# A change to a kernel

A Trainium2 kernel in raw Bass. Each change is traced through the code before it is run; then its result is given, and at the end why.

## The inputs

From the reference program:

~~~python
D_MODEL = 1024
BATCH = 1
SEQ = 512
DEPTH = 2
DEC_BATCH = 8
DEC_SEQ = 1
PAST_LEN = 2048
PAGE_SIZE = 128
N_MIXERS = 2
N_GMLP = (DEPTH + 1) // 2
N_ATT = DEPTH // 2
CHUNK = 128
GMLP_WIDTH = 2 * D_MODEL
GMLP_GROUPS = 8
GMLP_GROUP_DIM = GMLP_WIDTH // GMLP_GROUPS
N_HEADS = 16
HEAD_DIM = D_MODEL // N_HEADS
N_KV_HEADS = 4
GROUP = N_HEADS // N_KV_HEADS
IDX_HEADS = 8
IDX_DIM = 64
TOPK_MAX = 256
Q_BLOCK = 128
ROPE_THETA = 10000.0
IDX_SCALE = (IDX_DIM ** -0.5) * (IDX_HEADS ** -0.5)
ATT_SIZES = (N_HEADS * HEAD_DIM, N_KV_HEADS * HEAD_DIM, N_KV_HEADS * HEAD_DIM,
             IDX_HEADS * IDX_DIM, IDX_DIM, IDX_HEADS)
ATT_PROJ = sum(ATT_SIZES)
PEER_HEADS = 8
N_KEYS = 128
N_EXPERTS = N_KEYS * N_KEYS
PEER_TOPK = 16
PEER_KEY_DIM = 256
PEER_HALF = PEER_KEY_DIM // 2
PEER_BLOCK = 128
EPS = 1e-6
kernel_name = "gmlp_dsa_peer_hybrid_step"
~~~

The reference program's inputs, by name, type and shape:

~~~text
x_prompt: float32 [1, 512, 1024]
x_sample: float32 [8, 1, 1024]
cache_k: float32 [1, 160, 128, 4, 64]
cache_v: float32 [1, 160, 128, 4, 64]
cache_idx_k: float32 [1, 160, 128, 64]
page_table: int32 [8, 16]
norm_mix_g: float32 [2, 1024]
norm_ffn_g: float32 [2, 1024]
gmlp_w_in: float32 [1, 1024, 4096]
gmlp_v_g: float32 [1, 2048]
gmlp_w_s: float32 [1, 8, 128, 128]
gmlp_b_s: float32 [1, 8, 128]
gmlp_w_out: float32 [1, 2048, 1024]
att_w_in: float32 [1, 1024, 2120]
att_q_norm_g: float32 [1, 64]
att_k_norm_g: float32 [1, 64]
att_idx_k_norm_g: float32 [1, 64]
att_w_out: float32 [1, 1024, 1024]
peer_w_q: float32 [2, 1024, 2048]
peer_sub_k1: float32 [2, 128, 128]
peer_sub_k2: float32 [2, 128, 128]
peer_u: float32 [2, 16384, 1024]
peer_v: float32 [2, 16384, 1024]
~~~

## The kernel

This version passes the check below. Parts that the changes do not touch are left out, as marked.

~~~python
import math
from contextlib import ExitStack
import numpy as np
import concourse.bass as bass
from concourse import mybir
F32 = mybir.dt.float32
F32R = mybir.dt.float32r
BF16 = mybir.dt.bfloat16
U32 = mybir.dt.uint32
I32 = mybir.dt.int32
ALU = mybir.AluOpType
ACT = mybir.ActivationFunctionType
AX = mybir.AxisListType.X
P = 128
D = 1024
KC = D // P
TP, TS = 512, 8
T = TP + TS
HT = T // 2
NB = 5
# ... lines 21 to 25 left out
NHEAD, NKV, HD, IH = 16, 4, 64, 8
# ... lines 27 to 34 left out
NDOT = NGR * TOPK
# ... lines 36 to 40 left out
RB = 4
# ... lines 42 to 60 left out
        self.at = 0
    def up(self, by=1):
        self.at = self.at + by
# ... lines 64 to 69 left out
PAST, PAGES, NPOOL = 2048, 16, 160
SK = PAST + 1
UNIT = 4
NU = PAGES // UNIT
UK = UNIT * P
IDX_SCALE = (HD ** -0.5) * (IH ** -0.5)
KEEP_P, KEEP_S = 128, 256
LANES = P // TS
ITEMS = 4 * NHEAD
# ... lines 79 to 84 stand in the diff
    es = ExitStack()
    with es:
        def sem(name):
            return es.enter_context(nc.semaphore(name))
        START = 16512
        def at(name, shape, dt, offset):
            assert offset + int(np.prod(shape[1:])) * mybir.dt.size(dt) <= 212800, (name, offset)
            return nc.alloc_sbuf_tensor_at(name, shape, dt, offset=START + offset)
# ... lines 93 to 113 left out
        ms_at = place[0]
# ... lines 115 to 119 left out
        def region(start=None):
            p = [top if start is None else start]
            def take(name, shape, dt=F32):
                t = at(name, shape, dt, p[0])
                p[0] += (int(np.prod(shape[1:])) * mybir.dt.size(dt) + 31) // 32 * 32
                take.end = p[0]
                return t
            take.end = p[0]
            return take
        take = region()
# ... lines 130 to 148 left out
        take = region()
# ... lines 150 to 187 left out
        rows = [take(f"rows{r}", [P, D]) for r in range(RB)]
# ... lines 189 to 201 left out
        take = region()
# ... lines 203 to 209 left out
        take = region(gates_at)
        abuf[1], gbuf[1] = take("abuf1", [P, GRP, ND]), take("gbuf1", [P, NG, GRP, TG])
        assert take.end <= gates_end
        take = region()
# ... lines 214 to 219 left out
        v_tok = take("v_tok", [P, NB, 2 * P])
        qA = take("qA", [P, 8, T])
# ... lines 222 to 242 left out
        prob = [again_take(f"prob{r}", [P, 512]) for r in range(2)]
        prob += [at(f"prob{2 + r}", [P, 512], F32, qi_at + r * 2048) for r in range(2)]
        probT = [again_take(f"probT{r}", [P, 4, P]) for r in range(2)]
        o_tok = again_take("o_tok", [P, D])
        oS_tok = at("oS_tok", [P, 4 * P], F32, qi_at + 2 * 2048)
        pT_s = again_take("pT_s", [P, PAGES, P])
        take = region(max(after_tiles, again_take.end))
        relu = prob
        idxs = take("idxs", [P, 4, 512])
# ... lines 252 to 256 left out
        lanes = take("lanes", [P, 11], U32)
        lane_step = take("lane_step", [P, 3])
        lane_sum = take("lane_sum", [P, P])
        digit = take("digit", [P, 1], U32)
        bits = take("bits", [P, 1], U32)
        trial = take("trial", [P, 1], U32)
        flip = take("flip", [P, 1], U32)
        limit = take("limit", [P, 1], U32)
# ... lines 265 to 268 left out
        knew = take("knew", [P, 2, TS])
        pnew = take("pnew", [P, TS])
        pnewT = take("pnewT", [TS, P])
# ... lines 272 to 280 stand in the diff
        behind = h_take("behind", [P, SK])
        wiB = h_take("wiB", [HD, TS, LANES])
        passed = h_take("passed", [P, SK], BF16)
        tied = at("tied", [P, SK], F32, h_at)
# ... lines 285 to 290 stand in the diff
        raw_loaded = [sem(f"raw_loaded{r}") for r in range(4)]
        hi_done, lo_done, slab_done = sem("hi_done"), sem("lo_done"), sem("slab_done")
        acc_free_dve, acc_free_act = sem("acc_free_dve"), sem("acc_free_act")
# ... lines 294 to 322 left out
        att_loaded, sqh_done, traw_done = sem("att_loaded"), sem("sqh_done"), sem("traw_done")
        hs_done, hs_taken, rot_done = sem("hs_done"), sem("hs_taken"), sem("rot_done")
        rms_h_done, rope_done = sem("rms_h_done"), sem("rope_done")
        qM_ready, sel_ready = sem("qM_ready"), sem("sel_ready")
        prep_done, prep_taken = sem("prep_done"), sem("prep_taken")
# ... lines 328 to 333 stand in the diff
        log_done, log_taken, nmx_done = sem("log_done"), sem("log_taken"), sem("nmx_done")
        exp_done, ptr_done, pT_done, pv_done = sem("exp_done"), sem("ptr_done"), sem("pT_done"), sem("pv_done")
        o_done, oT_done, oT_hi, oT_lo = sem("o_done"), sem("oT_done"), sem("oT_hi"), sem("oT_lo")
# ... lines 337 to 339 left out
        s_ptr_done, s_pT_done = sem("s_ptr_done"), sem("s_pT_done")
# ... lines 341 to 343 left out
        dest = {"ki": lambda j: kiT[:], "wi": lambda j: wiT[:], "qi": lambda j: qiT[:, j, :],
                "k": lambda j: kT2[:, j, :], "v": lambda j: vA[:, j, :], "q": lambda j: qA[:, j, :]}
# ... lines 346 to 361 left out
                at_slab += [SLAB0[b] + ROUTE_SLABS[b] + r] * n
        at_slab += [NK + i for i in range(NDOT)]
# ... lines 364 to 370 stand in the diff
                sp.dma_start(raw[r][:], a["slabs"][n].rearrange("p (c m) -> p c m", c=KC)).then_inc(
                    raw_loaded[r], 16)
            sp.dma_start(x[:], a["xT"]).then_inc(x_loaded, 16)
            for r in range(4):
                load(r, r)
            def next_load(q, r):
                sp.wait_ge(slab_done, q * 4 + (r - 3))
                load(q * 4 + r, r)
            def loads(first, last):
                with sp.Fori(first // 4, last // 4, 1) as q:
                    for r in range(4):
                        next_load(q, r)
            def peer_loads(l, last):
# ... lines 384 to 386 left out
                def step(q, r):
                    next_load(q + (q0 + 1), r)
                    n = q * 4 + r
                    sp.wait_ge(acc_free_act, n + (l * NK + 3))
                    sp.dma_start(act_d[l][n], gelu[:, r % 2, :]).then_inc(act_stored[r % 2], 16)
                def steps(count):
                    with sp.Fori(done[0] // 4, (done[0] + count) // 4, 1) as q:
# ... lines 394 to 396 left out
                def store_gates(chunk, cpar, taken):
                    sp.wait_ge(gate_taken, taken)
                    sp.dma_start(gate_d[l][chunk], gout[cpar][:]).then_inc(gate_stored[cpar], 16)
                for b in range(NDB):
                    steps(ROUTE_SLABS[b])
                    if b == 0:
                        sp.wait_ge(route_done, l * NDB + 1)
                        sp.dma_start(route_d[l], route[0:D0]).then_inc(route_stored, 16)
                        sp.wait_ge(route_stored, 16 * (l + 1))
# ... lines 406 to 411 left out
                    with sp.Fori(q1, q1 + STEPS_OF[b] // 4, 1) as q:
                        for r in range(4):
                            step(q, r)
                            if r % 2:
                                half = q * 4 + (STEP0[b] - 4 * q1 + r + H0)
                                store_gates(q * 2 + (STEP0[b] // 2 - 2 * q1 + r // 2), r // 2, half * 2 + 4)
# ... lines 418 to 420 left out
            def page(b, u, j):
                return sp.value_load(table[0:1, bass.ds(b * PAGES + u * UNIT + j, 1)], min_val=0, max_val=NPOOL - 1)
            loads(4, BASE["s0"] + 4)
            def load_unit(u, b):
                sp.wait_ge(unit_used, u * TS + (b + 1))
                for j in range(UNIT):
                    sp.dma_start(unit[b % 4][:, j, :], a["ck"][bass.ds(page(b, u, j), 1)].squeeze(0)).then_inc(
                        unit_loaded[b % 4], 16)
            peer_loads(0, min(stop_slab, BASE["ao"]))
            if layers == 2:
                sp.wait_ge(att_loaded, 16 * N_ATT)
# ... lines 432 to 434 left out
                load_unit(0, 4)
                load_unit(0, 6)
# ... lines 437 to 448 stand in the diff
        def _(pe):
            def slab(n, r, par, m_hi, m_lo, start=True, stop=True, free=None, made=None):
# ... lines 451 to 454 left out
                for c in range(KC):
                    if made is not None:
                        made(c)
                    for w, m in ((w_hi[r], m_hi), (w_hi[r], m_lo), (w_lo[r], m_hi)):
                        for half in range(2):
                            last = pe.matmul(acc[:, par, half, 0:HT], w[:, c, :],
                                             m(c)[:, half * HT:(half + 1) * HT],
# ... lines 462 to 464 left out
            def dense(n, r, par, m_hi, m_lo, free, made=None):
# ... lines 466 to 468 left out
                for c in range(KC):
                    for w, m in ((w_hi[r], m_hi), (w_hi[r], m_lo), (w_lo[r], m_hi)):
                        last = pe.matmul(acc[:, 0, par, 0:ND], w[:, c, :], m(c),
# ... lines 472 to 548 left out
            def peer(l):
# ... lines 550 to 555 left out
                def s_only(count):
                    end = done[0] + count
# ... lines 558 to 569 left out
                def gates(half, par):
                    pe.wait_ge(hot_done, half + 1)
                    for q in range(2):
                        pe.wait_ge(gate_taken, half * 2 + q + 1)
# ... lines 574 to 652 left out
            def attention():
# ... lines 654 to 676 left out
                pe.wait_ge(att_loaded, 16 * N_ATT)
# ... lines 678 to 689 left out
                def index_of(i):
                    b, h = 1 + i // IH, i % IH
                    p0 = (h % 2) * HD
                    if i >= 2:
                        pe.wait_ge(relu_done, i - 1)
                    pe.matmul(acc[:, 0, i % 2, 0:(b + 1) * P], qiT[p0:p0 + HD, h // 2, b * P:(b + 1) * P],
                              kiT[p0:p0 + HD, 0:(b + 1) * P], start=True, stop=True).then_inc(idx_done, 1)
                pe.wait_ge(qM_ready, 1)
                for k in range(STEPS):
# ... lines 699 to 706 left out
                    pe.wait_ge(unit_loaded[r], 16 * UNIT * (2 * u + b // 4 + 1))
                    for half in range(2):
                        rows = slice(half * HD, (half + 1) * HD)
# ... lines 710 to 717 left out
                    last.then_inc(unit_used, 1)
                pe.wait_ge(s_relu_done, 2 * (NU - 1))
                pe.wait_ge(s_log_taken, NU - 1)
# ... lines 721 to 726 left out
                last.then_inc(s_new_done, 1)
                for u in range(NU + 1):
                    n = UK if u < NU else 1
                    pe.wait_ge(s_relu_done, 2 * NU + 1)
# ... lines 731 to 734 left out
                pe.wait_ge(s_log_taken, NU + 1)
                pe.wait_ge(relu_done, 3 * IH)
                for j in range(2):
                    for b, (t0, w) in enumerate(BLOCK):
                        bank = misc[0:w, 2 + j, b * P:(b + 1) * P] if b < 4 else acc[0:w, 0, 0, j * P:(j + 1) * P]
                        last = pe.transpose(bank, vA[:, j, t0:t0 + w], ident[:])
                last.then_inc(prep_done, 1)
                pe.wait_ge(s_score_taken, NU + 1)
# ... lines 743 to 747 left out
                for k in range(NU):
                    if k >= 2:
                        pe.wait_ge(s_pT_done, k - 1)
                    for j in range(UNIT):
                        g = k * UNIT + j
                        last = pe.transpose(misc[:, 2 + k % 2, j * P:(j + 1) * P], logits[:, g * P:(g + 1) * P], ident[:])
# ... lines 754 to 780 stand in the diff
                    pe.wait_ge(exp_done, i + 1)
                    if i >= 2:
                        pe.wait_ge(pT_done, i - 1)
                    if b and h in (1, 2):
                        pe.wait_ge(oT_lo, 2 * b)
                    for k in range(b + 1):
                        last = pe.transpose(acc[:, 1, i % 2, k * P:(k + 1) * P], prob[i % 4][:, k * P:(k + 1) * P],
                                            ident[:])
                    last.then_inc(ptr_done, 1)
                def pv(i):
                    b, h = divmod(i, NHEAD)
                    pe.wait_ge(pT_done, i + 1)
# ... lines 793 to 799 stand in the diff
                    pe.wait_ge(o_done, NHEAD * (b + 1))
                    pe.wait_ge(pT_done, min(NHEAD * (b + 1) + 1, ITEMS))
                    for k in range(8):
                        last = pe.transpose(acc[:, 1, k // 4, (k % 4) * P:(k % 4 + 1) * P], o_tok[:, k * P:(k + 1) * P],
# ... lines 804 to 820 stand in the diff
                last.then_inc(oS_turned, 1)
                pe.wait_ge(oT_lo, 8)
                pe.wait_ge(oS_done, 2)
# ... lines 824 to 834 left out
        def _(act):
# ... lines 836 to 861 left out
            act.dma_start(vgain[:], a["vgain"].partition_broadcast(P)).then_inc(loaded, 16)
            act.dma_start(mbias[:].rearrange("p g t -> p (g t)"), a["mbias"].partition_broadcast(P)).then_inc(loaded, 16)
# ... lines 864 to 926 left out
            def peer(l):
# ... lines 928 to 931 left out
                def s_step(q, r):
# ... lines 933 to 937 left out
                    act.activation(gelu[:, par, :], acc[:, 0, par, 0:ND], ACT.Gelu_apprx_tanh).then_inc(acc_free_act, 1)
# ... lines 939 to 943 left out
                def take_gates(half, cpar, hpar, w=HG):
                    for q in range(2):
                        act.wait_ge(gate_mm, half * 2 + q + 1)
# ... lines 947 to 972 left out
                for b, (t0, w) in enumerate(BLOCK[:NDB]):
# ... lines 974 to 1003 left out
                    with act.Fori(q1, q1 + STEPS_OF[b] // 4, 1) as q:
                        for r in range(4):
# ... lines 1006 to 1009 left out
                            half = q * 4 + (C0 * 2 - 4 * q1 + r + H0)
# ... lines 1011 to 1047 left out
            def attention():
# ... lines 1049 to 1058 left out
                def page(b, u, j):
                    return act.value_load(table[0:1, b * PAGES + u * UNIT + j:b * PAGES + u * UNIT + j + 1], min_val=0,
                                          max_val=NPOOL - 1)
                def load_unit(k):
                    u, b = divmod(k, TS)
                    act.wait_ge(unit_used, k + 1)
                    for j in range(UNIT):
                        act.dma_start(unit[b % 4][:, j, :], a["ck"][bass.ds(page(b, u, j), 1)].squeeze(0)).then_inc(
# ... lines 1067 to 1082 left out
                def take_products(u, n):
                    if u < NU:
                        keys = relu_s[:, u * UK:u * UK + n].rearrange("p (j h x) -> p j h x", j=UNIT, h=2)
                        act.activation(keys[:, :, 0], acc[0:HD, 1, u % 2, 0:UK // 2].rearrange(
                            "p (j x) -> p j x", j=UNIT), ACT.Relu).then_inc(s_relu_done, 1)
                        act.activation(keys[:, :, 1], misc[0:HD, u % 2, 0:UK // 2].rearrange(
                            "p (j x) -> p j x", j=UNIT), ACT.Relu).then_inc(s_relu_done, 1)
                    else:
                        act.activation(relu_s[:, PAST:SK], acc[0:HD, 1, 0, 0:n], ACT.Relu).then_inc(s_relu_done, 1)
# ... lines 1092 to 1094 left out
                act.dma_start(behind[:], a["behind"].partition_broadcast(P)).then_inc(behind_loaded, 16)
                for k in range(STEPS):
                    if k < IH:
                        for i in range(3 * k, 3 * k + 3):
# ... lines 1099 to 1102 left out
                            act.activation(relu[i % 2][:, 0:n], acc[:, 0, i % 2, 0:n], ACT.Relu).then_inc(relu_done, 1)
                    if k % TS == TS - 1:
                        act.wait_ge(unit_used, 4 + k + 1)
# ... lines 1106 to 1108 left out
                act.wait_ge(s_new_done, 1)
# ... lines 1110 to 1180 left out
        def _(dve):
# ... lines 1182 to 1263 left out
            def q_tiles(l):
                with dve.Fori(0, HTN // 2, 1) as i:
                    for r in range(2):
                        dve.wait_ge(slab_done, i * 2 + (BASE[f"q{l}"] + r + 1))
                        dve.tensor_copy(halves(qT[:, bass.ds(i * 2 + r, 1), :].squeeze(1)),
                                        acc[:, r, :, 0:HT]).then_inc(acc_free_dve, 1)
# ... lines 1270 to 1287 left out
            def chosen(w, heads, values, scratch, kv, ki, kf, sums, sums2, tv, tp, td, rw, rwf, place, pick, out,
# ... lines 1289 to 1294 left out
                for lo, hi, n, first in ((0, EDGE, TOPK, 0), (EDGE, TOPK, EDGE, EDGE * TOPK)):
                    each = [w, heads, hi - lo, n]
                    dve.tensor_tensor(sums[0:w, :, first:first + (hi - lo) * n].rearrange("p h (a b) -> p h a b", b=n),
                                      best[:, 0, :, lo:hi].unsqueeze(3).to_broadcast(each),
                                      best[:, 1, :, 0:n].unsqueeze(2).to_broadcast(each), ALU.add).then_inc(
# ... lines 1300 to 1315 left out
                dve.scalar_tensor_tensor(rwf[0:w, 0], rwf[0:w, 3], float(-TOPK), rwf[0:w, 2], ALU.mult,
                                         ALU.add).then_inc(dve_step, step.up())
                dve.scalar_tensor_tensor(rwf[0:w, 1], rwf[0:w, 3], float(-EDGE), rwf[0:w, 2], ALU.mult,
                                         ALU.add).then_inc(dve_step, step.up())
# ... lines 1320 to 1326 left out
                for k in range(TOPK):
                    to = flat(pick[0:w] if k else out[0:w, 0:2])
                    dve.scalar_tensor_tensor(to, flat(place[0:w]), float(k), kf[0:w, :, k:k + 1].to_broadcast(both),
                                             ALU.is_equal, ALU.mult).then_inc(dve_step, step.up())
                    dve.wait_ge(dve_step, step.at)
                    if k:
                        dve.tensor_tensor(out[0:w, 0:2], pick[0:w], out[0:w, 0:2], ALU.add).then_inc(dve_step, step.up())
# ... lines 1334 to 1337 left out
            def shares(w, heads, out, total):
                dve.tensor_reduce(total[0:w, 0], out[0:w, 2], AX, ALU.add).then_inc(dve_step, step.up())
# ... lines 1340 to 1359 left out
            def sample_routing(l):
# ... lines 1361 to 1363 left out
                dve.scalar_tensor_tensor(expertS[0:SR], routeS[0:SR, 0, 0], float(NK), routeS[0:SR, 1, 0], ALU.mult,
                                         ALU.add).then_inc(expertS_done, 1)
            def group_rows(l, g):
# ... lines 1367 to 1370 left out
                dve.tensor_tensor(hS[:, :, 0:PH * w].rearrange("p c (h t) -> p c h t", h=PH),
                                  h_hi[:, :, t0:t0 + w].bitcast(F32).unsqueeze(2).to_broadcast(each),
                                  h_lo[:, :, t0:t0 + w].bitcast(F32).unsqueeze(2).to_broadcast(each),
                                  ALU.add).then_inc(hS_done, 1)
            def dot(l, i):
# ... lines 1376 to 1382 left out
                dve.tensor_tensor_reduce(out=row, in0=acc[0:n, 1], in1=row, scale=1.0, scalar=0.0, op0=ALU.mult,
                                         op1=ALU.add, accum_out=dots[0:n, g, k:k + 1]).then_inc(rows_used, 1)
                if k == 2 and g + 1 < NGR:
                    group_rows(l, g + 1)
            def value(l, i):
# ... lines 1388 to 1395 left out
                if k == 0:
                    dve.tensor_scalar(v_sum, row, weights[0:n, g, 0:1], None, ALU.mult).then_inc(rows_used, 1)
                else:
                    dve.wait_ge(rows_used, u)
                    dve.scalar_tensor_tensor(v_sum, row, weights[0:n, g, k:k + 1], v_sum, ALU.mult, ALU.add).then_inc(
                        rows_used, 1)
            def group_add(l, g):
                dve.wait_ge(s_y_done, l * NGR + g + 1)
                t0, w = ((g - 1) * TG, TG) if g else (TP, TS)
                dve.tensor_tensor(x[:, :, t0:t0 + w], x[:, :, t0:t0 + w],
                                  misc[:, 2, 0:KC * w].rearrange("p (c t) -> p c t", c=KC), ALU.add).then_inc(
                    s_y_added, 1)
            def one_hots(half, t0, par, first):
                if not first:
                    dve.wait_ge(gate_mm, half * 2 - 2)
# ... lines 1411 to 1416 left out
            def peer(l):
# ... lines 1418 to 1431 left out
                for b in range(NDB):
# ... lines 1433 to 1439 left out
                    if b == 1:
                        dve.wait_ge(routeP_loaded, 16 * 3 * PH * (l + 1))
                        dve.scalar_tensor_tensor(expertP[:], routeP[:, :, 0], float(NK), routeP[:, :, 1], ALU.mult,
                                                 ALU.add).then_inc(expertP_done, 1)
# ... lines 1444 to 1450 left out
                    for r in range(STEPS_OF[b]):
                        for _ in range(STEP_DOTS[b > 0][r]):
                            next_dot()
                        half = H0 + STEP0[b] + r
# ... lines 1455 to 1457 left out
                def weigh(j, c):
# ... lines 1459 to 1464 left out
                    dve.tensor_tensor(abuf[par][:, c, :].rearrange("p (n t) -> p n t", t=TG),
                                      abuf[par][:, c, :].rearrange("p (n t) -> p n t", t=TG),
                                      gbuf[par][:, :, c, :], ALU.mult).then_inc(y_mult, 1)
# ... lines 1468 to 1479 left out
                dve.tensor_tensor(weights[0:SR, 0], dots[0:SR, 0], routeS[0:SR, 2, 0], ALU.mult).then_inc(
                    weights_done, 1)
                dve.tensor_tensor(weights[:, 1:NGR], dots[:, 1:NGR], routeP[:, :, 2], ALU.mult).then_inc(weights_done, 1)
# ... lines 1483 to 1487 left out
                for n in range(NK):
# ... lines 1489 to 1502 left out
                    dve.tensor_tensor(x[:, c, D0:TP], x[:, c, D0:TP], acc[:, 0, c % 2, 0:ND],
                                      ALU.add).then_inc(acc_free_dve, 1)
            def attention():
                base = BASE["att"]
                n_norm, n_rot = [0], [0]
                dve.wait_ge(att_loaded, 16 * N_ATT)
# ... lines 1509 to 1514 left out
                def after(s):
# ... lines 1516 to 1519 left out
                    if kind in NORMED:
                        dve.wait_ge(hs_done, n_norm[0] + 1)
                        dve.tensor_scalar(halves(ms_h[:]), misc[:, 0:2, 0:HT], 1.0 / HD, EPS, ALU.mult,
                                          ALU.add).then_inc(hs_taken, 1)
                    n = n_rot[0]
                    dve.wait_ge(rot_done, n + 1)
                    dve.tensor_tensor(halves(rb[:]), acc[:, par, :, 0:HT], halves(sinT[:]), ALU.mult).then_inc(
# ... lines 1527 to 1529 left out
                    if kind in NORMED:
                        dve.tensor_tensor(ra[n % 2][:], ra[n % 2][:], rb[:], ALU.add).then_inc(ra_used, 1)
# ... lines 1532 to 1535 left out
                    else:
                        dve.tensor_tensor(dest[kind](j), ra[n % 2][:], rb[:], ALU.add).then_inc(ra_used, 1)
# ... lines 1538 to 1541 left out
                for s in range(20):
# ... lines 1543 to 1545 left out
                    src = acc[:, par, :, 0:HT]
                    if kind in NORMED:
                        g = NORMED[kind]
                        dve.tensor_scalar(halves(traw[par][:]), src, again[:, g:g + 1], None, ALU.mult).then_inc(
# ... lines 1550 to 1558 left out
                    if kind not in ROPED:
                        dve.tensor_copy(halves(dest[kind](j)), src).then_inc(acc_free_dve, 1)
                        dve.wait_ge(acc_free_dve, DVE_TILES["att"] + s + 3)
# ... lines 1562 to 1567 stand in the diff
                for half in range(2):
                    for odd in range(2):
                        dve.tensor_copy(qi_rows[half * HD:(half + 1) * HD, :, odd:8:2],
                                        qiT[odd * HD:(odd + 1) * HD, :, TP:T].rearrange("d i b -> d b i")).then_inc(
                            dve_step, step.up())
                for h in range(NHEAD):
                    p, kk, odd = h // 8, h // 4 % 2, h % 2
                    dve.tensor_copy(diag(qM[:, p, :], P + 16)[kk * HD:(kk + 1) * HD, :, h],
                                    qA[odd * HD:(odd + 1) * HD, h // 2, TP:T]).then_inc(dve_step, step.up())
# ... lines 1577 to 1583 left out
                dve.tensor_scalar(wi_tok[:].rearrange("p b h -> p (b h)"), misc[:, 2, 0:4 * IH], IDX_SCALE, None,
                                  ALU.mult).then_inc(dve_step, step.up())
                shape = [HD, TS, LANES]
                dve.scalar_tensor_tensor(wiB[:], misc[0:HD, 3, 0:TS].unsqueeze(2).to_broadcast(shape), IDX_SCALE,
                                         e64[:].unsqueeze(2).to_broadcast(shape), ALU.mult, ALU.mult).then_inc(
# ... lines 1589 to 1599 left out
                def search():
# ... lines 1601 to 1603 left out
                    dve.wait_ge(s_score_taken, NU + 1)
# ... lines 1605 to 1619 left out
                    dve.scalar_tensor_tensor(tied[:], score[:], cutoff[:, 0:1], behind[:], ALU.is_equal,
                                             ALU.mult).then_inc(dve_step, step.up())
# ... lines 1622 to 1633 left out
                for i in range(3 * IH):
# ... lines 1635 to 1637 left out
                    if h:
                        dve.wait_ge(idx_added, i)
                        dve.scalar_tensor_tensor(idxs[:, b, 0:n], relu[i % 2][:, 0:n], wi_tok[:, b, h:h + 1],
                                                 idxs[:, b, 0:n], ALU.mult, ALU.add).then_inc(idx_added, 1)
                    else:
                        dve.tensor_scalar(idxs[:, b, 0:n], relu[i % 2][:, 0:n], wi_tok[:, b, h:h + 1], None,
                                          ALU.mult).then_inc(idx_added, 1)
                dve.wait_ge(idx_added, 3 * IH)
                for b in range(1, 4):
                    diagonal = idxs[:, b, b * P:(b + 1) * P]
                    dve.tensor_tensor(diagonal, diagonal, cbias[:], ALU.add).then_inc(dve_step, step.up())
                dve.wait_ge(dve_step, step.at)
                for _ in range(KEEP_P // 8):
                    for b in range(1, 4):
                        dve.max(m8[:, b - 1, :], idxs[:, b, 0:(b + 1) * P]).then_inc(dve_step, step.up())
# ... lines 1653 to 1657 left out
                for b in range(1, 4):
                    keys = idxs[:, b, 0:(b + 1) * P]
                    dve.tensor_scalar(keys, keys, LOW, OUT, ALU.not_equal, ALU.mult).then_inc(dve_step, step.up())
                dve.tensor_copy(idxs[:, 0, 0:P], cbias[:]).then_inc(dve_step, step.up())
                dve.wait_ge(dve_step, step.at)
                search()
                dve.wait_ge(s_log_taken, NU + 1)
                dve.tensor_tensor_reduce(out=logits[:], in0=logits[:], in1=score[:], scale=1.0, scalar=LOW,
                                         op0=ALU.add, op1=ALU.max, accum_out=smx[:, 0:1]).then_inc(
                    dve_step, step.up())
                dve.wait_ge(dve_step, step.at)
                dve.tensor_scalar(smx[:, 1:2], smx[:, 0:1], -(HD ** -0.5), None, ALU.mult).then_inc(s_max_done, 1)
# ... lines 1670 to 1672 left out
                dve.tensor_scalar(logits[:], logits[:], smx[:, 3:4], None, ALU.mult).then_inc(s_prob_done, 1)
                dve.wait_ge(s_prob_done, 1)
                dve.tensor_scalar(pnew[:], e8[:], logits[:, PAST:SK], None, ALU.mult).then_inc(s_prob_done, 1)
                def biased(i):
                    b = i // NHEAD
                    n = (b + 1) * P
# ... lines 1679 to 1685 stand in the diff
                    dve.tensor_scalar(nmx[:, i:i + 1], mx[:, i:i + 1], -(HD ** -0.5), None, ALU.mult).then_inc(
                        nmx_done, 1)
                def output(i):
                    b, h = divmod(i, NHEAD)
                    dve.wait_ge(exp_done, i + 1)
                    if b and h == 0:
                        dve.wait_ge(oT_done, 2 * b)
# ... lines 1693 to 1699 stand in the diff
                        b = (i - 3) // NHEAD - 1
                        for k in range(2):
                            dve.wait_ge(oT_hi, 2 * b + k + 1)
                            part = h_hi[:, 4 * k:4 * k + 4, b * P:(b + 1) * P]
                            dve.tensor_tensor(h_lo[:, 4 * k:4 * k + 4, b * P:(b + 1) * P],
                                              acc[:, 1, k, :].rearrange("p (k t) -> p k t", t=P), part.bitcast(F32),
                                              ALU.subtract).then_inc(oT_lo, 1)
                    if i < ITEMS:
                        biased(i)
                    if 3 <= i < ITEMS + 3:
# ... lines 1710 to 1713 left out
                for m in range(8):
                    dve.wait_ge(slab_done, BASE["ao"] + m + 1)
                    dve.tensor_tensor(halves(x[:, m, :]), halves(x[:, m, :]), acc[:, m % 2, :, 0:HT], ALU.add).then_inc(
# ... lines 1717 to 1727 left out
        def _(pool):
# ... lines 1729 to 1752 left out
            def peer(l):
                q0 = BASE[f"s{l}"] // 4
                def fetch(i):
                    half, i0 = divmod(i, NDOT)
# ... lines 1757 to 1765 left out
                    pool.indirect_dma_start(out=rows[n % RB][0:rows_of], out_offset=None,
                                            in_=a[f"v{l}" if half else f"u{l}"],
                                            in_offset=bass.IndirectOffsetOnAxis(ap=expert, axis=0)).then_inc(
# ... lines 1769 to 1785 left out
            peer(0)
            if layers == 2:
                pool.wait_ge(acc_free_dve, DVE_TILES["att"] + 2)
# ... lines 1789 to 1796 stand in the diff
                def scale(s):
                    if s in normed:
                        n, m = normed[s]
# ... lines 1800 to 1802 left out
                        pool.tensor_tensor(dest[kind](j), ra[n % 2][:], rms_h[m % 2][:], ALU.mult).then_inc(rrms_used, 1)
                        pool.wait_ge(rrms_used, m + 1)
                        pool.sem_inc(rope_done, 1)
                for s in range(20):
# ... lines 1807 to 1809 left out
                    if kind in ROPED:
# ... lines 1811 to 1814 left out
                        pool.tensor_tensor(ra[n % 2][:], traw[s % 2][:], cosT[:], ALU.mult).then_inc(ra_done, 1)
                        if kind in NORMED:
                            normed[s] = n, n_rms[0]
                            n_rms[0] += 1
# ... lines 1819 to 1824 stand in the diff
                peer(1)
                pool.wait_ge(kv_out, 48)
# ... lines 1827 to 1833 left out
def att_slabs(i):
    w = np.asarray(i["att_w_in"])[0]
    q, k, v, qi, ki, wi = np.split(w, np.cumsum([NHEAD * HD, NKV * HD, NKV * HD, IH * HD, HD]), axis=1)
# ... lines 1837 to 1839 left out
def rotary():
    f = np.float32
    half = HD // 2
    inv = np.exp(f(-math.log(10000.0)) * np.arange(half, dtype=f) / f(half)).astype(f)
    pos = np.concatenate([np.arange(TP), np.full(TS, PAST)]).astype(f)
# ... lines 1845 to 1849 left out
def layout(i, layers=2):
# ... lines 1851 to 1886 left out
    if layers == 2:
# ... lines 1888 to 1890 left out
        own = np.arange(P)[:, None] // LANES == np.arange(TS)[None, :]
        lane, lane_sample = np.arange(P) % LANES, np.arange(P) // LANES
        u32 = np.uint32
        top, every = u32(1 << 31), u32(0xFFFFFFFF)
        digits = lane[:, None].astype(u32) << (28 - 4 * np.arange(8, dtype=u32))[None, :]
# ... lines 1896 to 1899 left out
        arrays |= {
            "cos": cos, "sin": sin, "rot": swap,
            "headones": np.kron(np.eye(2, dtype=f), np.ones((HD, HD), f)),
            "again": g,
            "cbias": np.where(t <= s, f(0), f(OUT)).astype(f),
            "sel8": np.tile(np.eye(IH, dtype=f), (1, TS)),
            "e64": np.kron(np.eye(TS, dtype=f), np.ones((IH, 1), f)),
            "e8": own.astype(f), "lanes": lanes, "behind": np.arange(SK, 0, -1).astype(f),
# ... lines 1908 to 1913 stand in the diff
        }
    return {k: np.ascontiguousarray(v) for k, v in arrays.items()}
def kernel(**inputs):
# ... lines 1917 to 1920 left out
    a = {n: nc.dram_tensor(f"{n}_in", v.shape, mybir.dt.from_np(v.dtype), kind="ExternalInput").ap()
# ... lines 1922 to 1931 left out
~~~

## The check

Each version is built for the chip and then run in the instruction-level simulator with its race detector on. The run must end, and the outputs must be finite and agree with the reference within bounds. A version can fail by a data race, a semaphore race, a deadlock, NaN or inf, wrong values, a read of memory that it has not written, or a refusal by the build. The simulator fills memory that was never written with NaN and refuses most reads of bytes that still belong to an earlier tile.

## Change 1, to the kernel above

~~~diff
--- before.py
+++ after.py
@@ -79,6 +79,9 @@
 DIGITS = 32 // 4 + 3
 STEPS = NU * TS
 OUT = -1.0e30
+VSLOTS, VPAGES = 3, 2
+VSTEPS = PAGES // VPAGES
+VSTAGES = 2 * VSTEPS
 def build(nc, a, outs, layers=2):
     LAST_L = layers - 1
     stop_slab = N_SLABS if layers == 2 else BASE["att"]
@@ -272,9 +275,16 @@
         oS = take("oS", [P, 8, TS])
         smx = take("smx", [P, 4])
         table = take("table", [1, TS * PAGES], I32)
+        unit_at = take.end
         unit = [take(f"unit{r}", [P, UNIT, 2 * P + HD]) for r in range(4)]
         qM = take("qM", [P, 2, TS * (P + 16)])
+        v_take = region(unit_at)
+        vquad = [v_take(f"vquad{r}", [P, 4, VPAGES, 2 * P]) for r in range(VSLOTS)]
+        assert v_take.end <= take.end
+        tableB = at("tableB", [P, TS * PAGES], I32, take.end)
         logits = take("logits", [P, SK])
+        pageP = at("pageP", [P, TS * PAGES], U32, ms_at)
+        rowno = at("rowno", [P, 1], F32, take.end - 4096)
         h_take = region(h_at)
         relu_s = h_take("relu_s", [HD, SK])
         score = h_take("score", [P, SK])
@@ -285,6 +295,7 @@
         assert h_take.end <= h_at + 2 * 4 * KC * T
         acc = es.enter_context(nc.psum_tensor("acc", [P, 2, 2, 512], F32))
         misc = es.enter_context(nc.psum_tensor("misc", [P, 4, 512], F32))
+        log_bank = [acc[:, 0, 0], acc[:, 0, 1], misc[:, 1], misc[:, 3]]
         act_d = [nc.dram_tensor(f"act_d{l}", [NK, P, ND], F32).ap() for l in range(2)]
         gate_d = [nc.dram_tensor(f"gate_d{l}", [NG, P, NK, TG], F32).ap() for l in range(2)]
         route_d = [nc.dram_tensor(f"route_d{l}", [D0, 3, PH, TOPK], F32).ap() for l in range(2)]
@@ -328,6 +339,9 @@
         idx_done, relu_done, idx_added = sem("idx_done"), sem("relu_done"), sem("idx_added")
         unit_loaded = [sem(f"unit_loaded{r}") for r in range(4)]
         unit_used = sem("unit_used")
+        vquad_loaded = [sem(f"vquad_loaded{r}") for r in range(VSLOTS)]
+        vquad_gathered = [sem(f"vquad_gathered{r}") for r in range(VSLOTS)]
+        vquad_used, pageP_done = sem("vquad_used"), sem("pageP_done")
         s_new_done, s_relu_done = sem("s_new_done"), sem("s_relu_done")
         s_score_done, s_score_taken = sem("s_score_done"), sem("s_score_taken")
         s_log_taken = sem("s_log_taken")
@@ -364,7 +378,7 @@
         FETCH_AT = [n - 2 for n in at_slab]
         assert len(FETCH_AT) == OPS
         N_CONST = 10
-        N_ATT = 13
+        N_ATT = 15
         @block.sync
         def _(sp):
             def load(n, r):
@@ -437,12 +451,16 @@
                 with sp.Fori(1, NU, 1) as u:
                     for b in range(0, TS, 2):
                         load_unit(u, b)
-                with sp.Fori(0, TS, 1) as b:
-                    for u in range(NU):
-                        sp.wait_ge(unit_used, b * NU + (STEPS + u + 1))
-                        for j in range(UNIT):
-                            sp.dma_start(unit[u][:, j, 0:2 * P],
-                                         a["cv"][bass.ds(page(b, u, j), 1)].squeeze(0)).then_inc(unit_loaded[u], 16)
+                sp.wait_ge(s_new_done, 1)
+                for s in range(VSTAGES):
+                    half, step = divmod(s, VSTEPS)
+                    if s >= VSLOTS:
+                        sp.wait_ge(vquad_used, s - VSLOTS + 1)
+                    for b in range(4):
+                        at_page = (4 * half + b) * PAGES + step * VPAGES
+                        value = sp.value_load(table[0:1, at_page:at_page + 1], min_val=0, max_val=NPOOL - 1)
+                        sp.dma_start(vquad[s % VSLOTS][:, b, 0, :], a["cv"][bass.ds(value, 1)].squeeze(0)).then_inc(
+                            vquad_loaded[s % VSLOTS], 16)
                 loads(BASE["ao"] + 4, BASE["s1"] + 4)
                 peer_loads(1, N_SLABS)
         @block.tensor
@@ -754,27 +772,29 @@
                     last.then_inc(s_ptr_done, 1)
                 pe.wait_ge(s_pT_done, NU - 1)
                 pe.transpose(misc[0:TS, 2, 0:P], pnew[:], ident[:]).then_inc(s_ptr_done, 1)
-                def s_values(k):
-                    b, u = divmod(k, NU)
-                    if k == 0:
-                        pe.wait_ge(s_pT_done, NU + 1)
-                    out = misc[b % 4 * 32:b % 4 * 32 + 32, 2, b // 4 * 2 * P:(b // 4 + 1) * 2 * P]
-                    rows = slice(b // 2 * 32, b // 2 * 32 + 32)
-                    pe.wait_ge(unit_loaded[u], 16 * UNIT * (2 * NU + b + 1))
-                    for j in range(UNIT):
-                        last = pe.matmul(out, pT_s[:, u * UNIT + j, rows], unit[u][:, j, 0:2 * P],
-                                         start=u == 0 and j == 0, stop=False)
-                    last.then_inc(unit_used, 1)
-                    if u == NU - 1:
-                        last = pe.matmul(out, pnewT[:, rows], v_tok[0:TS, 4, :], start=False, stop=True)
-                        if b == TS - 1:
+                def s_values(s):
+                    half, step = divmod(s, VSTEPS)
+                    slot = s % VSLOTS
+                    out = [misc[b * 32:b * 32 + 32, 2, half * 2 * P:(half + 1) * 2 * P] for b in range(4)]
+                    rows = [slice((4 * half + b) // 2 * 32, (4 * half + b) // 2 * 32 + 32) for b in range(4)]
+                    pe.wait_ge(vquad_loaded[slot], 16 * 4 * (s // VSLOTS + 1))
+                    pe.wait_ge(vquad_gathered[slot], 16 * 4 * (s // VSLOTS + 1))
+                    for j in range(VPAGES):
+                        for b in range(4):
+                            last = pe.matmul(out[b], pT_s[:, step * VPAGES + j, rows[b]], vquad[slot][:, b, j, :],
+                                             start=step == 0 and j == 0, stop=False)
+                    last.then_inc(vquad_used, 1)
+                    if step == VSTEPS - 1:
+                        for b in range(4):
+                            last = pe.matmul(out[b], pnewT[:, rows[b]], v_tok[0:TS, 4, :], start=False, stop=True)
+                        if half:
                             last.then_inc(s_pv_done, 1)
                 def log_of(i):
                     b, h = divmod(i, NHEAD)
                     p0 = (h % 2) * HD
-                    if i >= 2:
-                        pe.wait_ge(log_taken, i - 1)
-                    pe.matmul(acc[:, 0, i % 2, 0:(b + 1) * P], qA[p0:p0 + HD, h // 2, b * P:(b + 1) * P],
+                    if i >= 4:
+                        pe.wait_ge(log_taken, i - 3)
+                    pe.matmul(log_bank[i % 4][:, 0:(b + 1) * P], qA[p0:p0 + HD, h // 2, b * P:(b + 1) * P],
                               kT2[p0:p0 + HD, h // 4, 0:(b + 1) * P], start=True, stop=True).then_inc(log_done, 1)
                 def turn(i):
                     b, h = divmod(i, NHEAD)
@@ -793,7 +813,7 @@
                     if i >= 2:
                         pe.wait_ge(o_done, i - 1)
                     for k in range(b + 1):
-                        last = pe.matmul(misc[:, i % 2, 0:HD], probT[i % 2][:, k, :],
+                        last = pe.matmul(misc[:, 0, (i % 2) * HD:(i % 2 + 1) * HD], probT[i % 2][:, k, :],
                                          v_tok[:, k, (h // 4) * HD:(h // 4 + 1) * HD], start=k == 0, stop=k == b)
                     last.then_inc(pv_done, 1)
                 def block_output(b):
@@ -804,17 +824,21 @@
                                             ident[:])
                         if k % 4 == 3:
                             last.then_inc(oT_done, 1)
+                pe.wait_ge(s_pT_done, NU + 1)
                 for i in range(ITEMS + 4):
                     if i >= NHEAD + 3 and (i - 3) % NHEAD == 0:
                         block_output((i - 3) // NHEAD - 1)
-                    if i < ITEMS:
+                    if i % 2 == 0 and i < ITEMS:
+                        if i >= 4:
+                            pe.wait_ge(log_taken, i - 2)
                         log_of(i)
+                        log_of(i + 1)
                     if 2 <= i < ITEMS + 2:
                         turn(i - 2)
                     if 3 <= i < ITEMS + 3:
                         pv(i - 3)
-                    if i % 2 and i < ITEMS:
-                        s_values(i // 2)
+                    if i % 4 == 3 and i < ITEMS:
+                        s_values(i // 4)
                 pe.wait_ge(oS_tok_done, 1)
                 for c in range(4):
                     last = pe.transpose(misc[:, 3, c * P:(c + 1) * P], oS_tok[:, c * P:(c + 1) * P], ident[:])
@@ -1562,6 +1586,7 @@
                         dve.sem_inc(rope_done, 1)
                 after(19)
                 dve.wait_ge(rope_done, 20)
+                dve.tensor_scalar(pageP[:], tableB[:], float(P), rowno[:, 0:1], ALU.mult, ALU.add).then_inc(pageP_done, 1)
                 def diag(t, width):
                     return t.rearrange("p (b w) -> p b w", w=width)
                 qi_rows = diag(qiM[:], HD + 8)
@@ -1679,7 +1704,7 @@
                     dve.wait_ge(log_done, i + 1)
                     if i >= 4:
                         dve.wait_ge(ptr_done, i - 3)
-                    dve.tensor_tensor_reduce(out=prob[i % 4][:, 0:n], in0=acc[:, 0, i % 2, 0:n], in1=idxs[:, b, 0:n],
+                    dve.tensor_tensor_reduce(out=prob[i % 4][:, 0:n], in0=log_bank[i % 4][:, 0:n], in1=idxs[:, b, 0:n],
                                              scale=1.0, scalar=LOW, op0=ALU.add, op1=ALU.max,
                                              accum_out=mx[:, i:i + 1]).then_inc(log_taken, 1)
                     dve.wait_ge(log_taken, i + 1)
@@ -1693,7 +1718,7 @@
                     dve.reciprocal(rinv[:, i:i + 1], psums[:, i:i + 1]).then_inc(dve_step, step.up())
                     dve.wait_ge(dve_step, step.at)
                     dve.wait_ge(pv_done, i + 1)
-                    dve.tensor_scalar(o_tok[:, h * HD:(h + 1) * HD], misc[:, i % 2, 0:HD],
+                    dve.tensor_scalar(o_tok[:, h * HD:(h + 1) * HD], misc[:, 0, (i % 2) * HD:(i % 2 + 1) * HD],
                                       rinv[:, i:i + 1], None, ALU.mult).then_inc(o_done, 1)
                 for i in range(ITEMS + 4):
                     if i >= NHEAD + 3 and (i - 3) % NHEAD == 0:
@@ -1789,8 +1814,9 @@
                 for dst, src in ((cosT, "cos"), (sinT, "sin"), (rot, "rot"), (headones, "headones"), (again, "again"),
                                  (cbias, "cbias"), (sel8, "sel8"), (e64, "e64"), (e8, "e8"), (lanes, "lanes"),
                                  (lane_step, "lane_step"), (lane_sum, "lane_sum"),
-                                 (table, "table")):
+                                 (table, "table"), (rowno, "rowno")):
                     pool.dma_start(dst[:], a[src]).then_inc(att_loaded, 16)
+                pool.dma_start(tableB[:], a["table"][0].partition_broadcast(P)).then_inc(att_loaded, 16)
                 norm(2)
                 n_ra, n_rms = [0], [0]
                 normed = {}
@@ -1819,6 +1845,18 @@
                         n_ra[0] += 1
                 scale(18)
                 scale(19)
+                pool.wait_ge(pageP_done, 1)
+                pool.wait_ge(s_new_done, 1)
+                for s in range(VSTAGES):
+                    half, step = divmod(s, VSTEPS)
+                    if s >= VSLOTS:
+                        pool.wait_ge(vquad_used, s - VSLOTS + 1)
+                    for b in range(4):
+                        k = (4 * half + b) * PAGES + step * VPAGES + 1
+                        pool.indirect_dma_start(out=vquad[s % VSLOTS][:, b, 1, :], out_offset=None,
+                                                in_=a["cv"].rearrange("n p f -> (n p) f"),
+                                                in_offset=bass.IndirectOffsetOnAxis(ap=pageP[:, k:k + 1], axis=0)).then_inc(
+                            vquad_gathered[s % VSLOTS], 16)
                 plain(BASE["ao"] // 4, 2)
                 norm(3)
                 plain(BASE["q1"] // 4, HTN // 4)
@@ -1908,6 +1946,7 @@
             "lane_step": (lane[:, None] * LANES ** np.arange(2, -1, -1)).astype(f),
             "lane_sum": (own[:, lane_sample] & (lane > 0)[:, None]).astype(f),
             "table": np.asarray(i["page_table"]).reshape(1, -1),
+            "rowno": np.arange(P, dtype=f)[:, None],
             "ck": np.concatenate([ck.reshape(NPOOL, P, 2, P).transpose(0, 3, 2, 1).reshape(NPOOL, P, 2 * P),
                                   cik.reshape(NPOOL, 2, HD, HD).transpose(0, 1, 3, 2).reshape(NPOOL, P, HD)], 2),
             "cv": np.asarray(i["cache_v"])[0].reshape(NPOOL, P, NKV * HD),
~~~

### Trace

1. Hunks in order.
- Constants: `VSLOTS, VPAGES = 3, 2`, VSTEPS = 8, VSTAGES = 16.
- SBUF: `vquad[0..2]` laid over `unit` and `qM`; `tableB` and `rowno` inside `logits`; `pageP` at `ms_at`.
- PSUM: `log_bank` = acc[0,0], acc[0,1], misc 1, misc 3.
- New semaphores `vquad_loaded`, `vquad_gathered`, `vquad_used`, `pageP_done`.
- `N_ATT` 13 to 15.
- SP: 16 stages of four DMAs into `vquad[s%3][:, b, 0]`.
- PE: `s_values` by stage; `log_of` on four banks; `pv` writes `misc[:, 0, (i % 2) * HD:...]`; main loop issues logs in pairs; `s_pT_done` wait hoisted.
- DVE: writes `pageP`; `biased` reads `log_bank`; `output` reads misc bank 0.
- Pool: loads `rowno`, `tableB`; gathers into `vquad[..][:, b, 1]`.
- Host: `rowno`.

2. Space. One `vquad` is 4·2·256·4 = 8192 bytes, three are 24576. `unit` is 4·320·4 = 5120 each, 20480 in all; `qM` is 2·8·144·4 = 9216; sum 29696. The assert holds. `vquad` covers the four units and the first 4096 bytes of `qM`. `logits` is 8196 bytes, padded to 8224; `tableB` takes its first 512 bytes, `rowno` four bytes at offset 4128. No growth.

3. Are `unit` and `qM` still read when `vquad` is first written? Both writers first wait `s_new_done >= 1`. PE increments it with `last.then_inc(s_new_done, 1)` after the whole `range(STEPS)` loop that reads the units, and the Trainium skill, "PSUM — Partial Sum Buffer", states that matmuls start and complete in program order. So the unit reads are over. The readers of `qM` after that point are in lines left out.

4. `tableB`, `rowno`, `pageP`. Pool issues 14 DMAs in the tuple plus `tableB`, 15, matching `16 * N_ATT`; DVE's `attention` begins with that wait, so both are loaded before `tensor_scalar(pageP...)`. Values reach 159·128+127 = 20479, the last row of the flattened `cv`, exact in fp32. Does `logits` overwrite `tableB` too early? Its writes follow PE's steps, which wait `qM_ready`; the increment of `qM_ready` and the users of `ms_at` are left out. Pool reads `pageP` behind `pageP_done`.

5. Value stages. s=0,1,2 use slots 0,1,2 with no `vquad_used` wait; PE waits 64 on each semaphore. s=3: writers wait `vquad_used >= 1`, PE waits 128 on slot 0. s=15: slot 0, writers wait 13, PE waits 64·6 = 384, and slot 0 receives s = 0,3,6,9,12,15, six stages. Each wait is for the full count of a slot, with SP and Pool on separate semaphores. Pages: SP takes `step*2`, Pool `step*2+1`; PE pairs them with `pT_s[:, step * VPAGES + j]`. `i % 4 == 3 and i < ITEMS` gives i = 3..63, s = 0..15. The four groups `out[b]` lie in four quadrants of misc 2, and half 0 stops at s=7 before half 1 starts at s=8, so no `start` clears an open group. These counts agree.

6. Log banks. Is misc 3 free for `log_of(3)` at i=2? The transposes into `misc[:, 2 + k % 2]` use bank 3 for k=1,3; the hoisted `pe.wait_ge(s_pT_done, NU + 1)` covers all four takes and `pnewT`. Misc 1 held sample products and then sample scores; `pe.wait_ge(s_score_taken, NU + 1)` precedes. Reuse: at i=4 PE waits `log_taken >= 2`, then writes banks 0 and 1, read by `biased(0)`, `biased(1)`. At i=62 it waits 60 and writes banks 2 and 3, last read by `biased(58)`, `biased(59)`. The final transposes into misc 3 come after `turn(63)`, which waits `exp_done >= 64`, downstream of `biased(63)`. Bank reuse is ordered.

7. Deadlock from the earlier waits? PE at i=4 needs `biased(1)`, which needs only `log_done >= 2`, given at i=0. DVE `biased(4)` needs `log_done >= 5` (PE i=4) and `ptr_done >= 1` (`turn(0)`, PE i=2). At the block edge, PE i=19 runs `block_output(0)`, waiting `o_done >= 16`, from `output(15)` at DVE iteration 18, taking the left-out call as `output(i - 3)`; that needs `biased(18)`, `log_of(18)` at PE i=18, and `pv(15)` at PE i=18. PE i=20 waits `log_taken >= 18`, already met. No cycle appears.

8. `pv` and `output`. Before the change `pv(i)` wrote `misc[:, i % 2, 0:HD]`: two banks in turn. Now both parities share bank 0 on all 128 partitions: columns 0:64 and 64:128. The wait is unchanged:
`if i >= 2: pe.wait_ge(o_done, i - 1)`.
- `pv(0)` at PE i=3 writes columns 0:64, increments `pv_done` to 1.
- `output(0)` waits `pv_done >= 1` and reads columns 0:64.
- `pv(1)` at PE i=4 writes columns 64:128, waiting only `pT_done >= 2`, no `o_done`.
- `pv(2)` waits `o_done >= 1`, so `output(0)` is done, but `output(1)` reads bank 0 unordered with it.
- `pv(63)` waits `o_done >= 62`, which covers `output(61)`, not `output(62)`.

9. Does another wait at PE i=4 order `pv(1)` after `output(0)`? `log_taken >= 2` gives `biased(1)`. `turn(2)` waits `exp_done >= 3`, giving `biased(2)`, and `pT_done >= 1`. All come before DVE iteration 3, where `output(0)` follows `biased(3)`. In the other direction `output(0)` waits on `pv` only for `pv_done >= 1`. In a middle trip, `pv(41)` at PE i=44 is behind `log_taken >= 42` (`biased(41)`), `turn(42)` (`biased(42)`) and `o_done >= 40` (`output(39)`), while `output(40)` sits in DVE iteration 43. Neither direction is ordered.

10. Do disjoint columns make it safe? The Trainium skill, "PSUM — Partial Sum Buffer", states that a TensorE write and a VectorE read in the same bank and quadrant collide even at different addresses, that the hardware does not arbitrate, and that the guard must be by bank and quadrant. Both accesses cover all four quadrants of misc 0. This is raw Bass, so only the written waits guard it. The accumulation itself stays right: `pv(i+1)` with `start` clears bits, not data, after the group of `pv(i)` is closed. The fault is the bank conflict alone.

11. Weighing. Space, value-stage counts and log-bank reuse close on printed lines; the aliases over `qM`, `logits` and `ms_at` depend on lines left out, and a fault there could also be an unordered access. The printed fault is `pv(i+1)` writing misc bank 0 while `output(i)` reads it, with no semaphore between them on any schedule, first at `pv(1)` against `output(0)`. The forecast is a data race by PSUM bank conflict.

Verdict before the run: it fails with a data race (chance of passing: 10 in 100).

### Result

The version failed with a data race.

~~~text
PsumBankConflict: PSUM bank conflict (core 0): PE WRITE(misc) and the earlier DVE READ(misc) both use PSUM bank 4, partitions 0-31, and nothing orders them: the earlier instruction is DVE instruction #2455 and engine PE is only synchronized with DVE instructions through #2450.
Prior Instruction I-31124 : DVE TensorScalarPtr wait:S[pv_done]>=1 out=[dt.float32@o_tok_181_set:[[1024, 128], [1, 64]]] in=[dt.float32@misc_set:[[2048, 128], [1, 64]], dt.float32@rinv_161_set:[[64, 128], [1, 1]]] op0=AluOpType.mult reverse0=False op1=AluOpType.bypass reverse1=False apply_transpose=False is_tensor_scalar_addr=False is_scalar_tensor_tensor=False is_tensor_tensor_scan=False negate_second_output=False  update:S[o_done]++1
Current Instruction I-13658 :  PE Matmult wait:S[pT_done]>=2 out=[dt.float32@misc_set+64:[[2048, 128], [1, 64]]] in=[dt.float32@v_tok_155_set:[[1280, 128], [1, 64]], dt.float32@probT1_180_set:[[512, 128], [1, 128]]] start_tensor_calc=True stop_tensor_calc=True tile_size=(128, 128) tile_position=(0, 0)  update:S[pv_done]++1
~~~

## Trying a fix

Steps 8 to 10 found this: bank 4 is misc bank 0, the DVE read with `pv_done>=1` is `output(0)`, and the PE write at `misc_set+64` with `pT_done>=2` is `pv(1)`. The repair must order each `pv(i)` after `output(i - 1)`; the other banks are occupied.

~~~diff
--- before.py
+++ after.py
@@ -811,6 +811,6 @@
                     b, h = divmod(i, NHEAD)
                     pe.wait_ge(pT_done, i + 1)
-                    if i >= 2:
-                        pe.wait_ge(o_done, i - 1)
+                    if i:
+                        pe.wait_ge(o_done, i)
                     for k in range(b + 1):
                         last = pe.matmul(misc[:, 0, (i % 2) * HD:(i % 2 + 1) * HD], probT[i % 2][:, k, :],
~~~

Each `pv(i)` now starts after `output(i - 1)`, and `output(i)` already waits for `pv(i)`, so misc bank 0 has one user at a time. At PE trip i + 3 the needed output belongs to DVE trip i + 2, whose log and turn come from earlier PE trips; at a block edge `block_output` also precedes it. No cycle appears. Left-out uses of `ms_at` and `qM` could still hide a second race. Chance of passing: 84 in 100.

The patched version passed the check.

The run confirms that the added wait clears the conflict and that no deadlock follows; the patched version was not run on a chip. It cures the fault and gives up the overlap of `pv(i)` with `output(i - 1)`. "The repair must order" is too strong: `log_bank` took `misc[:, 1]`, and returning it to `pv` would be another place to mend. The forecast's "DVE trip i + 2" rests on a left-out call.

## Why change 1 failed

The deciding rule comes from the Trainium skill, "PSUM — Partial Sum Buffer": two engines in one bank and quadrant collide even at disjoint columns. Before the change, `misc[:, i % 2, 0:HD]` put neighbouring items in different banks, so `pe.wait_ge(o_done, i - 1)` had only the reader two items back to cover.

A chip would be harmed whenever the two accesses overlap: the page states a `PSUM_COLLISION` error and mostly wrong data for the colliding reader (not run).

The trace in hindsight. Steps 8 to 10 decided it, and they hold. One clause of step 11 is too broad: `pv(16)`, `pv(32)` and `pv(48)` follow a `block_output` whose `o_done` wait covers `output(15)`, `output(31)` and `output(47)`, so those three pairs are ordered. Steps 3 and 4 rested on left-out lines for the readers of `qM`, the increment of `qM_ready` and the users of `ms_at`; step 7 guessed the call `output(i - 3)`. The patched version leaves the `vquad`, `tableB`, `rowno` and `pageP` aliases as they were and passed, so those doubts close for the simulator's check. The trace named no second fault, and the run showed none.

To carry over. When a change packs two alternating PSUM buffers into column ranges of one bank on the same quadrants, check that the matmul's wait covers the reader of the other range too: a wait written for two banks covers only the reader two trips back.
